# A change to a kernel

A Trainium2 kernel in raw Bass. Each change is traced through the code before it is run; then its result is given, and at the end why.

## The inputs

From the reference program:

~~~python
D_MODEL = 1024
BATCH = 1
SEQ = 256
DEPTH = 2
N_MIXERS = 3
CHUNK = 64
D_FF = 2816
LN_EPS = 1e-5
NORM_EPS = 1e-6
DN_ALPHA = (2 * DEPTH) ** 0.25
DN_BETA = (8 * DEPTH) ** -0.25
GLA_HEADS = 4
GLA_DK = D_MODEL // (2 * GLA_HEADS)
GLA_DV = D_MODEL // GLA_HEADS
GLA_KEY = GLA_HEADS * GLA_DK
GLA_VAL = GLA_HEADS * GLA_DV
GLA_RANK = 16
GLA_TAU = 16.0
GLA_SPLITS = (GLA_KEY, GLA_KEY, GLA_VAL, GLA_VAL, GLA_RANK)
RET_HEADS = 4
RET_DK = D_MODEL // RET_HEADS
RET_DV = 2 * D_MODEL // RET_HEADS
RET_KEY = RET_HEADS * RET_DK
RET_VAL = RET_HEADS * RET_DV
RET_SPLITS = (RET_KEY, RET_KEY, RET_VAL, RET_VAL)
ROPE_BASE = 10000.0
SSD_INNER = 2 * D_MODEL
SSD_HEADDIM = 64
SSD_HEADS = SSD_INNER // SSD_HEADDIM
SSD_GROUPS = 4
SSD_HPG = SSD_HEADS // SSD_GROUPS
SSD_STATE = 128
SSD_CONV = 4
SSD_CONV_DIM = SSD_INNER + 2 * SSD_GROUPS * SSD_STATE
SSD_SPLITS = (SSD_INNER, SSD_CONV_DIM, SSD_HEADS)
N_LAYERS_A = len(range(0, DEPTH, N_MIXERS))
DEPTH_2 = 1
HEAD_DIM = 64
def setup_inputs(seed=0):
    out = dict(first_inputs(seed))
    for name, value in second_inputs(seed + 1).items():
        if name != "x":
            out[name + "_2"] = value
    return out
def setup_inputs(seed=0):
    import zlib
    import numpy as np
    out = dict(_drawn_inputs(seed))
    spreads = {}
    factors = {'gla_b_gate': 5.616,
     'gla_norm_g': 8.0,
     'ret_norm_g': 24.624,
     'b_forget_2': 64.0,
     'ln1_b_2': 2.925,
     'ln2_b_2': 2.869}
    for name, (base, spread) in spreads.items():
        noise = np.random.default_rng([zlib.crc32(name.encode()), seed]).standard_normal(out[name].shape)
        drawn = base * np.exp(spread * noise) if base else spread * noise
        out[name] = __import__('jax').numpy.asarray(drawn.astype(out[name].dtype))
    for name, factor in factors.items():
        out[name] = (out[name] * factor).astype(out[name].dtype)
    return out
~~~

## The kernel

This version passes the check below. Parts that the changes do not touch are left out, as marked.

~~~python
from contextlib import ExitStack
import concourse.bass as bass
import numpy as np
from concourse import mybir
F32 = mybir.dt.float32
F32R = mybir.dt.float32r
U32 = mybir.dt.uint32
ALU = mybir.AluOpType
ACT = mybir.ActivationFunctionType
AX_X = mybir.AxisListType.X
P = 128
D = 1024
TOK = 256
TB = TOK // P
KC = D // P
NCOL = 512
TILE = 2048
POOL_COLS = 1024
# ... lines 19 to 33 left out
LN_EPS, NORM_EPS = 1e-5, 1e-6
# ... lines 35 to 52 left out
LAYER_STARTS = (N_FFN0, N_GLA, N_FFN1, N_FFN2, N_RET, N_FFN3, N_SEC, N_FF2, N_TILES)
def build(nc, io):
    ctx = ExitStack()
    with ctx:
        def sb(name, shape, dt=F32, where=ctx):
            return where.enter_context(nc.sbuf_tensor(name, shape, dt))
        def sem(name):
            return ctx.enter_context(nc.semaphore(name))
# ... lines 61 to 67 stand in the diff
        mv = sb("mean_var", [P, 8, 2])
        rstd = sb("rstd", [P, 8])
        minus_half = sb("minus_half", [P, 8])
        g_bg = sb("gla_b_gate", [P, GLA_HEADS])
        g_ss = sb("gla_sumsq", [P, 8])
        a_pick = sb("att_pick", [P, P], F32R)
        a_bf = sb("att_b_forget", [P, HEADS], F32)
# ... lines 75 to 78 left out
        w_hi = sb("weights_hi", [P, RING, TILE], F32R)
        w_lo = sb("weights_lo", [P, RING, TILE], F32R)
        raw = sb("weights_raw", [P, RING, TILE])
        x_both = sb("operand", [P, KC, 2, TOK], F32R)
        x_hi, x_lo = x_both[:, :, 0, :], x_both[:, :, 1, :]
        xn = sb("normalised", [P, TB, D])
        resid = sb("residual", [P, TB, D])
        ln_rows = sb("ln_rows", [P, 2, D])
        cst = sb("constants", [P, 4, P])
        ident, tri, later_of, ones = (cst[:, i, :] for i in range(4))
        squares = sb("squares", [P, D])
        bank = ctx.enter_context(nc.psum_tensor("psum", [P, 8, NCOL], F32))
        acc = bank[:, 0:4, :]
        work = bank[:, 4:8, :]
        x_turned = xn[:, :, :].rearrange("p b n -> p (b n)")
# ... lines 94 to 102 left out
        with ExitStack() as ph:
            g_qT = sb("gla_qT", [P, GLA_HEADS, TOK], F32, ph)
            g_kT = sb("gla_kT", [P, GLA_HEADS, TOK], F32, ph)
            g_v = sb("gla_v", [P, TB, D], F32, ph)
            g_r = sb("gla_r", [P, TB, D], F32, ph)
# ... lines 108 to 125 left out
        with ExitStack() as ph:
            r_qk = sb("ret_qkT", [P, 2, KC, TOK], F32, ph)
            r_v = sb("ret_v", [P, TB, 2 * D], F32R, ph)
            r_g = sb("ret_g", [P, TB, 2 * D], F32, ph)
# ... lines 130 to 142 left out
            r_sum = r_g[:, 0, 0:D].rearrange("p (j b t) -> p j b t", j=2, b=2)
# ... lines 144 to 146 left out
        with ExitStack() as ph:
# ... lines 148 to 176 left out
            sig = [as_pair(a_q[:, 1]), as_pair(a_k[:, 1]), squares[:, :].rearrange("p (t c) -> p t c", t=TB), a_v[:, 0]]
            gated = a_v[:, 1]
            merged = xn
        weight_loaded = [sem(f"weight_loaded{i}") for i in range(RING)]
        hi_split = sem("hi_split")
        piece_hi = sem("piece_hi")
        piece_split = sem("piece_split")
        lo_split = sem("lo_split")
        weights_used = sem("weights_used")
        pair_free = [sem("pair_free0"), sem("pair_free1")]
        x_loaded, ident_loaded = [sem("x_loaded0"), sem("x_loaded1")], sem("ident_loaded")
        warm_ready = sem("warm_ready")
        chunks_loaded = [sem(f"chunks_loaded{g}") for g in range(KC // 2)]
        quarter_loaded, half_loaded = [sem(f"quarter_loaded{k}") for k in range(3)], sem("half_loaded")
        x_hi_done, x_lo_done = sem("x_hi_done"), sem("x_lo_done")
        first_hi, first_lo = sem("first_hi"), sem("first_lo")
# ... lines 193 to 199 stand in the diff
        turned, turned_hi, operand_ready = sem("turned"), sem("turned_hi"), sem("operand_ready")
        silu_done, hid_done = sem("silu_done"), sem("hid_done")
        against_lo_copied, gate_summed, up_summed = sem("against_lo_copied"), sem("gate_summed"), sem("up_summed")
        hid_turned, hid_hi_done, hid_ready = sem("hid_turned"), sem("hid_hi_done"), sem("hid_ready")
        half_ready, wide_copied, last_gate_summed = sem("half_ready"), sem("wide_copied"), sem("last_gate_summed")
        dve_step, pool_step, act_step = sem("dve_step"), sem("pool_step"), sem("act_step")
        out_stored = sem("out_stored")
# ... lines 207 to 264 left out
        def _(sp):
            in_parts = lambda n, parts: io["weights"][n].rearrange("p n -> (p n)").rearrange("(k p n) -> k p n", k=parts, p=P)
            first_tile, second_tile = in_parts(0, 4), in_parts(1, 2)
            def load_chunks(g):
                sp.dma_start(x_turned[:, g * NCOL:(g + 1) * NCOL], io["x_turned"][g]).then_inc(chunks_loaded[g], 16)
            def load_quarter(k):
                sp.dma_start(raw[:, 0, k * NCOL:(k + 1) * NCOL], first_tile[k]).then_inc(quarter_loaded[k] if k < 3 else weight_loaded[0], 16)
# ... lines 272 to 278 left out
            sp.dma_start(raw[:, 1, 0:D], second_tile[0]).then_inc(half_loaded, 16)
            load_chunks(3)
            sp.dma_start(raw[:, 1, D:], second_tile[1]).then_inc(weight_loaded[1], 16)
# ... lines 282 to 284 left out
            with sp.Fori(0, rounds) as i:
                for n in range(RING, 2 * RING):
                    src = io["weights"][bass.ds(sp.snap(i * RING + n), 1)].rearrange("a p n -> (a p) n")
                    sp.wait_ge(lo_split, i * RING + (n - RING + 1))
                    sp.dma_start(raw[:, n % RING, :], src).then_inc(weight_loaded[n % RING], 16)
            for n in range(RING * (rounds + 1), N_TILES):
                sp.wait_ge(lo_split, n - RING + 1)
                sp.dma_start(raw[:, n % RING, :], io["weights"][n]).then_inc(weight_loaded[n % RING], 16)
            for tb in range(TB):
                for b in range(2):
                    cols = slice(b * NCOL, (b + 1) * NCOL)
                    sp.wait_ge(xn_ready, 4 * 7 + 2 * tb + b + 1)
                    sp.dma_start(io["out"][tb][:, cols], xn[:, tb, cols]).then_inc(out_stored, 16)
            sp.wait_ge(out_stored, 16 * 2 * TB)
        @block.gpsimd
        def _(pool):
            step = [0]
            def link(ins):
                step[0] += 1
                ins.then_inc(pool_step, 1)
                pool.wait_ge(pool_step, step[0])
            powers = [0]
            def inverse_root(out, n, var=None, scale=1.0, eps=0.0):
                powers[0] += 1
                pool.wait_ge(var_ready, powers[0])
# ... lines 310 to 317 stand in the diff
                pool.wait_ge(piece_hi, ln)
                nc.gpsimd.tensor_tensor(w_lo[:, s, 0:POOL_COLS], raw[:, s, 0:POOL_COLS], w_hi[:, s, 0:POOL_COLS].bitcast(F32),
                                        ALU.subtract).then_inc(piece_split, 1)
            def load_rows(ln):
                for j in range(2):
                    pool.dma_start(ln_rows[:, j, :], io["ln_rows"][2 * (ln - 1) + j:2 * (ln - 1) + j + 1, :]
                                   .to_broadcast([P, D])).then_inc(rows_loaded, 16)
            def residual(tb, alpha):
                nc.gpsimd.tensor_scalar(resid[:, tb, :], xn[:, tb, :], alpha, 0.0, ALU.mult, ALU.add).then_inc(resid_ready, 1)
            def layer_norm(ln):
                for tb in range(TB):
                    inverse_root(ln_rstd[:, tb:tb + 1], 1)
# ... lines 330 to 338 left out
            for tb in range(TB):
                pool.wait_ge(lo_split, 4 * tb + 8)
                pool.dma_start(xn[:, tb, :], io["x"][tb]).then_inc(x_loaded[tb], 16)
# ... lines 342 to 352 left out
            for u in range(4):
                for j in range(2):
# ... lines 355 to 358 left out
                    nc.gpsimd.tensor_tensor(qk[:, 0, :], by_cos[:, 0, :], by_sin[:, 1, :], ALU.subtract)
                    nc.gpsimd.tensor_tensor(qk[:, 1, :], by_sin[:, 0, :], by_cos[:, 1, :], ALU.add).then_inc(rope_done, 1)
            pool.wait_ge(ret_loaded, 32)
            def head_gain(h):
                pool.wait_ge(unit_copied, 3 + h)
                for tb in range(TB):
                    cols = slice(h * RET_DV, (h + 1) * RET_DV)
                    last = nc.gpsimd.tensor_tensor(r_g[:, tb, cols], r_g[:, tb, cols], r_gain, ALU.mult)
# ... lines 367 to 375 left out
            for br in range(2):
                for g, (tb, heads) in enumerate(groups):
                    pool.wait_ge(weight_ready, 3 * br + g + 1)
                    for h in heads:
                        p = a_p[:, h, block_cols(tb)]
                        last = nc.gpsimd.tensor_scalar(p, p, a_sum[:, tb, h:h + 1], 0.0, ALU.mult, ALU.add)
# ... lines 382 to 385 left out
        def _(act):
            step = [0]
            def link(ins):
                step[0] += 1
                ins.then_inc(act_step, 1)
                act.wait_ge(act_step, step[0])
            def split_hi(n, i=0, first_piece=False):
# ... lines 393 to 398 left out
                if first_piece:
                    nc.scalar.activation(w_hi[:, s, 0:POOL_COLS], raw[:, s, 0:POOL_COLS], ACT.Copy).then_inc(piece_hi, 1)
                whole = slice(POOL_COLS if first_piece else 0, 2 * D)
                nc.scalar.activation(w_hi[:, s, whole], raw[:, s, whole], ACT.Copy).then_inc(hi_split, 1)
# ... lines 403 to 408 left out
                    act.wait_ge(turned, turns[what] + 2 * tb + b + 1)
                    nc.scalar.activation(x_hi[:, 4 * b:4 * b + 4, tb * P:(tb + 1) * P],
                                         banks[:, b, :].rearrange("p (c t) -> p c t", c=4),
                                         ACT.Copy).then_inc(turned_hi, 1)
            def layer_norm(ln, end):
                for tb in range(TB):
                    act.wait_ge(mean_ready, 2 * (ln - 1) + tb + 1)
# ... lines 416 to 425 stand in the diff
                    if ln == 8:
                        continue
                    if tb == 0 and ln != 2:
                        split_hi(end)
                    if tb == 0 and ln == 2:
                        split_hi(end + 1, first_piece=True)
                    if tb == 1:
                        split_hi(end + 2)
                    rows_hi(f"ln{ln}", tb, block_acc(tb))
                    if tb == 0 and ln != 2:
                        split_hi(end + 1, first_piece=True)
# ... lines 437 to 476 left out
            def against_lo_half(what, half, n, banks, out, scale=1.0):
# ... lines 478 to 481 left out
                nc.scalar.activation(out, against_lo(banks), ACT.Copy, scale=scale).then_inc(wide_copied, 1)
            def unit(n, u, out, func=ACT.Copy, scale=1.0):
# ... lines 484 to 486 left out
                ins = nc.scalar.activation(out, src, func, scale=scale)
                ins.then_inc(pair_free[u % 2], 1)
                split_hi(n + 4)
            def quarter_hi_first(n, k):
                cols = slice(k * NCOL, (k + 1) * NCOL)
                act.wait_ge((half_loaded if k < 2 else weight_loaded[1]) if n else quarter_loaded[k] if k < 3 else weight_loaded[0], 16)
                nc.scalar.activation(w_hi[:, n, cols], raw[:, n, cols], ACT.Copy).then_inc(first_hi if k < 3 else hi_split, 1)
# ... lines 494 to 519 left out
            link(nc.scalar.activation(g_t[:, :, :], g_t[:, :, :], ACT.Exp))
            nc.scalar.activation(g_t[:, :, :], g_t[:, :, :], ACT.Ln, bias=1.0).then_inc(ln1p_ready, 1)
            unit(n + 4, 2, as_pair(g_qT[:, :, :]), scale=GLA_DK ** -0.5)
            act.wait_ge(cum_ready, 1)
            nc.scalar.activation(k_far, k_far, ACT.Exp, scale=1.0 / GLA_TAU)
            nc.scalar.activation(q_far, g_cum[:, :, P:TOK], ACT.Exp, scale=1.0 / GLA_TAU)
            nc.scalar.activation(g_up[:, :, :], g_mid[:, :, :], ACT.Exp, scale=1.0 / GLA_TAU)
            nc.scalar.activation(g_dn[:, :, :], g_mid[:, :, :], ACT.Exp, scale=-1.0 / GLA_TAU).then_inc(exp_ready, 1)
# ... lines 528 to 531 left out
            def gained_hi(tb, b):
                act.wait_ge(turned, turns["gla"] + 2 * b + tb + 1)
                for half in range(2):
                    last = nc.scalar.activation(x_hi[:, 4 * b + half:4 * b + 4:2, tb * P:(tb + 1) * P],
                                                pairs[b][:, tb, :].rearrange("p (c t) -> p c t", c=4)[:, half::2, :],
                                                ACT.Copy, scale=g_gain[:, half:half + 1])
                last.then_inc(turned_hi, 1)
            def gate_copied(u):
                act.wait_ge(pair_free[u % 2], u // 2 + 1)
                act.sem_inc(unit_copied, 1)
            def square_sums(tb):
                for h in range(GLA_HEADS):
                    act.wait_ge(gla_o, 2 * tb + h // 2 + 1)
                    src = acc[:, 2 * tb + h // 2, (h % 2) * GLA_DV:(h % 2 + 1) * GLA_DV]
                    link(nc.scalar.activation(g_junk[:, :], src, ACT.Square,
                                              accum_out=g_ss[:, 4 * tb + h:4 * tb + h + 1]))
                act.sem_inc(var_ready, 1)
# ... lines 549 to 582 left out
            act.dma_start(r_gain, io["ret_gain"].to_broadcast([P, RET_DV])).then_inc(ret_loaded, 16)
# ... lines 584 to 593 left out
            for u in range(8, 12):
# ... lines 595 to 600 left out
                act.sem_inc(unit_copied, 1)
# ... lines 602 to 613 left out
            act.dma_start(a_bf[:, :], io["b_forget"].to_broadcast([P, HEADS])).then_inc(att_loaded, 16)
            layer_norm(6, N_SEC)
            n = N_SEC
            def part(u, out, scale=1.0, mid=None):
# ... lines 618 to 621 left out
                nc.scalar.activation(out, pairs[u % 2], ACT.Copy, scale=scale).then_inc(pair_free[u % 2], 1)
            def halves(u, banks, out, scale=1.0, mid=None, late=None):
# ... lines 624 to 636 left out
            def copy_sums():
                act.wait_ge(cum_f, 1)
                nc.scalar.activation(a_c[:, :, :], acc[:, 1, 0:TB * HEADS].rearrange("p (t h) -> p t h", t=TB), ACT.Copy)
                nc.scalar.activation(a_cT[:, 0, :], acc[0:HEAD_DIM + HEADS, 0, 0:TOK], ACT.Copy, scale=-1.0).then_inc(cT_copied, 1)
            def softmax_exp(br, g):
                tb, heads = groups[g]
                act.wait_ge(max_ready, 3 * br + g + 1)
                for h in heads:
                    ins = nc.scalar.activation(a_p[:, h, block_cols(tb)], a_p[:, h, block_cols(tb)], ACT.Exp,
                                               bias=a_max[:, 1, tb, h:h + 1], accum_out=a_sum[:, tb, h:h + 1])
# ... lines 647 to 654 left out
            def stick_abs(r):
                rows = slice(4 * r, 4 * r + 4)
                act.wait_ge(sb_masked, r + 1)
                link(nc.scalar.activation(a_pt[:, rows, :], a_p[:, rows, :], ACT.Abs))
            def stick_small(r):
                rows = slice(4 * r, 4 * r + 4)
                link(nc.scalar.activation(a_pt[:, rows, :], a_pt[:, rows, :], ACT.Exp, scale=-1.0))
            def stick_ln(r):
                rows = slice(4 * r, 4 * r + 4)
                nc.scalar.activation(a_pt[:, rows, :], a_pt[:, rows, :], ACT.Ln, bias=1.0).then_inc(sb_ln, 1)
# ... lines 665 to 673 left out
            def gate(j):
# ... lines 675 to 682 left out
                act.sem_inc(sig_done, 1)
# ... lines 684 to 698 left out
            halves(1, (pairs[1], pairs[0]), a_qi[:, 0:4, :], mid=copy_small)
            split_hi(n + 6)
            act.wait_ge(lf_in, 1)
            link(nc.scalar.activation(a_lf[:, 1], a_lf[:, 1], ACT.Exp))
            nc.scalar.activation(a_lf[:, 1], a_lf[:, 1], ACT.Ln, bias=1.0).then_inc(lf_ln, 1)
            halves(2, (pairs[1], pairs[0]), a_qi[:, 4:8, :], mid=lambda: relu_dots(0), late=lambda: relu_dots(1))
# ... lines 705 to 719 left out
            halves(8, pairs, a_q[:, 0], HEAD_DIM ** -0.5)
            split_hi(n + 20)
            pt_copy(0, (0, 2))
            halves(9, pairs, a_k[:, 0], mid=lambda: pt_copy(0, (4, 6)))
# ... lines 724 to 801 left out
        def _(dve):
            step = [0]
            def mark(ins):
                step[0] += 1
                ins.then_inc(dve_step, 1)
                return step[0]
            def link(ins):
                dve.wait_ge(dve_step, mark(ins))
            def split_lo(n, i=0):
# ... lines 811 to 813 left out
                dve.wait_ge(hi_split, i * RING + (n + 1))
                nc.vector.tensor_tensor(w_lo[:, s, :], raw[:, s, :], w_hi[:, s, :].bitcast(F32),
                                        ALU.subtract).then_inc(lo_split, 1)
            def turn_lo(what, hi, lo, banks, swap=0):
                for b in banks:
                    dve.wait_ge(turned_hi, turns[what] + b + 1)
                    pair = lambda t: t[:, 2 * b:2 * b + 2, :]
                    nc.vector.tensor_tensor(pair(lo), two(work[:, (b + swap) % 4, :]), pair(hi).bitcast(F32),
                                            ALU.subtract).then_inc(operand_ready, 1)
            def rows_lo(what, tb, banks, which=(0, 1)):
                for b in which:
                    dve.wait_ge(turned_hi, turns[what] + 2 * tb + b + 1)
                    part = lambda t: t[:, 4 * b:4 * b + 4, tb * P:(tb + 1) * P]
                    nc.vector.tensor_tensor(part(x_lo), banks[:, b, :].rearrange("p (c t) -> p c t", c=4),
                                            part(x_hi).bitcast(F32), ALU.subtract).then_inc(operand_ready, 1)
# ... lines 829 to 847 stand in the diff
                    for b in range(2):
                        if (ln, tb, b) != (8, 1, 0):
                            evacuate(tb, b)
                        if held and (tb, b) == (1, 0):
                            rows_lo("ln2", 0, block_acc(0), (0,))
                    dve.wait_ge(evacuated, 4 * (ln - 1) + 2 * tb + 2)
                    sums = [row_sum[:, 2 * tb + b:2 * tb + b + 1] for b in range(2)]
# ... lines 855 to 897 stand in the diff
                        if not held or tb == 1:
                            rows_lo(f"ln{ln}", tb, block_acc(tb), (0,))
                        if tb == 1:
                            split_lo(end + 2)
                        if not held or tb == 1:
                            rows_lo(f"ln{ln}", tb, block_acc(tb), (1,))
            count = [0]
            def sum_half(what, half, banks, out, scale=1.0):
                dve.wait_ge(wide_copied, copied_value(what, half))
                return nc.vector.scalar_tensor_tensor(out=out, in0=against_hi(banks), scalar=scale, in1=out, op0=ALU.mult, op1=ALU.add)
            def ffn(n0, f):
                j0 = f * FFN_STEPS
                def hidden(j, up, i=0):
                    dve.wait_ge(silu_done, i * 3 + j + 1)
                    nc.vector.tensor_tensor(hid[:, 0:2, :], silu_g[:, :, :], up, ALU.mult).then_inc(hid_done, 1)
                def hidden_lo(j, slot, src, i=0):
                    dve.wait_ge(hid_hi_done, i * 3 + j + 1)
                    nc.vector.tensor_tensor(hid_lo[:, 2 * slot:2 * slot + 2, :], src,
                                            hid_hi[:, 2 * slot:2 * slot + 2, :].bitcast(F32),
                                            ALU.subtract).then_inc(hid_ready, 1)
# ... lines 918 to 930 left out
                def summed_step(j, i=0):
# ... lines 932 to 935 left out
                    for part, (at, banks) in enumerate(halves_of(j)):
                        dve.wait_ge(against_lo_copied, i * 6 + 2 * summed_before(f, j) + part + 1)
                        nc.vector.tensor_tensor(gate_up[:, at:at + 2, :], against_hi(banks), gate_up[:, at:at + 2, :],
                                                ALU.add).then_inc(up_summed if at else gate_summed, 1)
# ... lines 940 to 950 left out
            def quarter_lo_first(n, k):
                cols = slice(k * NCOL, (k + 1) * NCOL)
                dve.wait_ge(first_hi if k < 3 else hi_split, 3 * n + k + 1 if k < 3 else n + 1)
                nc.vector.tensor_tensor(w_lo[:, n, cols], raw[:, n, cols], w_hi[:, n, cols].bitcast(F32),
                                        ALU.subtract).then_inc(first_lo if k < 3 else lo_split, 1)
            def x_lo_first(g):
                dve.wait_ge(x_hi_done, g + 1)
                part = lambda t: t[:, 2 * g:2 * g + 2, :]
                nc.vector.tensor_tensor(part(x_lo), part(x_raw), part(x_hi).bitcast(F32), ALU.subtract).then_inc(x_lo_done, 1)
            nc.vector.memset(squares[:, 0:P], 1.0).then_inc(warm_ready, 1)
# ... lines 961 to 971 left out
            def tail_lo(lo, whole, hi, count):
                dve.wait_ge(tail_hi_done, count)
                nc.vector.tensor_tensor(lo[:, :, :], whole[:, :, :], hi[:, :, :].bitcast(F32), ALU.subtract).then_inc(tail_ready, 1)
# ... lines 975 to 977 left out
            nc.vector.tensor_tensor(second(g_tail_parts[:, :, :]), second(g_tail[:, :, :]), second(g_tail_parts[:, :, :]).bitcast(F32),
                                    ALU.subtract).then_inc(tail_ready, 1)
            split_lo(n + 3)
            split_lo(n + 4)
            link(nc.vector.memset(g_s[:, 0:TB, :, :], 0.0))
            split_lo(n + 5)
            dve.wait_ge(z_ready, 1)
            for h in range(GLA_HEADS):
                last = nc.vector.tensor_scalar(g_z[:, h, :], acc[:, h, 0:TOK], g_bg[:, h:h + 1], None, ALU.add)
            link(last)
            nc.vector.scalar_tensor_tensor(out=g_t[:, :, :], in0=g_z[:, :, :], scalar=-1.0, in1=g_z[:, :, :],
                                           op0=ALU.mult, op1=ALU.min).then_inc(naz_ready, 1)
            split_lo(n + 6)
            dve.wait_ge(ln1p_ready, 1)
            link(nc.vector.scalar_tensor_tensor(out=g_z[:, :, :], in0=g_z[:, :, :], scalar=0.0, in1=g_t[:, :, :],
                                                op0=ALU.min, op1=ALU.subtract))
            for h in range(GLA_HEADS):
                last = nc.vector.tensor_tensor_scan(g_cum[:, h, :], block_keep, g_z[:, h, :], 0.0, ALU.mult, ALU.add)
            link(last)
            cum_b = g_cum[:, :, :].rearrange("p h (b t) -> p (h b) t", t=P)
            nc.vector.tensor_tensor(k_far, g_cum[:, :, P - 1:P].to_broadcast([P, GLA_HEADS, P]), g_cum[:, :, 0:P], ALU.subtract)
            nc.vector.tensor_tensor(g_mid[:, :, :].rearrange("p h (b t) -> p (h b) t", t=P), cum_b,
                                    cum_b[:, :, CHUNK - 1:CHUNK].to_broadcast([P, TB * GLA_HEADS, P]),
                                    ALU.subtract).then_inc(cum_ready, 1)
# ... lines 1002 to 1006 left out
            nc.vector.tensor_tensor(k_far, g_kT[:, :, 0:P], k_far, ALU.mult)
            nc.vector.tensor_tensor(q_far, g_qT[:, :, P:TOK], q_far, ALU.mult)
            nc.vector.tensor_tensor(g_up[:, :, :], g_qT[:, :, :], g_up[:, :, :], ALU.mult)
            nc.vector.tensor_tensor(g_dn[:, :, :], g_kT[:, :, :], g_dn[:, :, :], ALU.mult).then_inc(dec_ready, 1)
# ... lines 1011 to 1016 left out
            def gated_output(tb):
# ... lines 1018 to 1021 left out
                for h in range(2, 4):
                    cols, src, root = head(h)
                    last = nc.vector.tensor_scalar(g_v[:, tb, cols], src, root, None, ALU.mult)
                mark(last)
                dve.wait_ge(unit_copied, 1)
                for h in range(2):
                    cols, src, root = head(h)
                    last = nc.vector.scalar_tensor_tensor(out=g_v[:, tb, cols], in0=src, scalar=root, in1=g_r[:, tb, cols],
                                                          op0=ALU.mult, op1=ALU.mult)
                last.then_inc(mixed, 1)
            def gated_rest():
                dve.wait_ge(dve_step, step[0])
                dve.wait_ge(unit_copied, 2)
                for tb in range(TB):
                    cols = slice(2 * GLA_DV, 4 * GLA_DV)
                    nc.vector.tensor_tensor(g_v[:, tb, cols], g_v[:, tb, cols], g_r[:, tb, cols], ALU.mult).then_inc(mixed, 1)
            def gained_lo(tb, b):
                dve.wait_ge(turned_hi, turns["gla"] + 2 * b + tb + 1)
                for half in range(2):
                    part = lambda t: t[:, 4 * b + half:4 * b + 4:2, tb * P:(tb + 1) * P]
                    last = nc.vector.scalar_tensor_tensor(
                        out=part(x_lo), in0=pairs[b][:, tb, :].rearrange("p (c t) -> p c t", c=4)[:, half::2, :],
                        scalar=g_gain[:, half:half + 1], in1=part(x_hi).bitcast(F32), op0=ALU.mult, op1=ALU.subtract)
# ... lines 1045 to 1063 left out
            def values_lo(u, copied):
                dve.wait_ge(pair_free[u % 2], copied)
                cols = slice(max(u - 4, 0) * NCOL, (max(u - 4, 0) + 1) * NCOL)
                nc.vector.tensor_tensor(v_lo[:, :, cols], pairs[u % 2], r_v[:, :, cols].bitcast(F32), ALU.subtract).then_inc(v_split, 1)
# ... lines 1068 to 1086 left out
            for u in range(5, 8):
# ... lines 1088 to 1091 left out
                if u == 6:
                    dve.wait_ge(rs_hi, 1)
                    nc.vector.tensor_tensor(s_lo, r_s, s_hi.bitcast(F32), ALU.subtract).then_inc(rs_split, 1)
                if u == 5:
                    for h in range(RET_HEADS):
                        dve.wait_ge(rs_ready, h + 1)
                        nc.vector.tensor_tensor(r_s[:, h, :], acc[:, h, 0:CAUSAL], decay[:, h, :],
                                                ALU.mult).then_inc(rs_decayed, 1)
# ... lines 1100 to 1108 left out
            def normed_output(tb):
# ... lines 1110 to 1117 left out
                dve.sem_inc(ret_normed, 1)
            def gated_head(h):
                dve.wait_ge(gate_ready, h + 1)
                cols = slice(h * RET_DV, (h + 1) * RET_DV)
                nc.vector.tensor_tensor(r_o[:, :, cols], r_o[:, :, cols], r_g[:, :, cols], ALU.mult).then_inc(mixed, 1)
            def quarter_lo(h):
                for b in range(2):
                    c = 4 * h + 2 * b
                    dve.wait_ge(turned_hi, turns["ret"] + 2 * h + b + 1)
                    nc.vector.tensor_tensor(r_lo[:, c:c + 2, :], two(quarter_pair[h][:, b, :]), ret_hi(c).bitcast(F32),
                                            ALU.subtract).then_inc(operand_ready, 1)
# ... lines 1129 to 1157 left out
            def index_scores(p):
# ... lines 1159 to 1172 left out
                dve.sem_inc(dots_used, 1)
# ... lines 1174 to 1178 left out
            def logits(br, g):
# ... lines 1180 to 1188 left out
                for h in heads:
                    b, i = h % 2, (h - heads[0]) // 2
                    src = acc[:, 2 * ((g + br) % 2) + b, i * width:(i + 1) * width]
                    last = nc.vector.tensor_tensor_reduce(
                        out=a_p[:, h, cols], in0=src, in1=a_p[:, h, cols] if br == 0 else causal[:, cols],
                        scale=1.0, scalar=-3.4e38, op0=ALU.add, op1=ALU.max, accum_out=a_max[:, 0, tb, h:h + 1])
                link(last)
                hs = slice(heads[0], heads[-1] + 1)
                if br == 0:
                    nc.vector.tensor_scalar(a_max[:, 1, tb, hs], a_max[:, 0, tb, hs], -1.0, None, ALU.mult).then_inc(max_ready, 1)
# ... lines 1199 to 1201 left out
                nc.vector.tensor_tensor(a_max[:, 1, tb, hs], a_c[:, tb, hs], a_max[:, 0, tb, hs], ALU.subtract).then_inc(max_ready, 1)
# ... lines 1203 to 1211 left out
            def out_lo(br):
                dve.wait_ge(o_hi_done, br + 1)
                part = lambda t: as_pair(t[:, 4 * br:4 * br + 4, :])
                nc.vector.tensor_tensor(part(a_ol), acc[:, 0:2, :], part(a_oh).bitcast(F32), ALU.subtract).then_inc(o_done, 1)
            strict4 = a_strict[:, :].rearrange("p (h c) -> p h c", h=1).to_broadcast([P, 4, CAUSAL])
            z = acc[:, 0:4, 0:CAUSAL]
            def stick_mask(r):
                dve.wait_ge(sb_z, r + 1)
                nc.vector.tensor_tensor(a_p[:, 4 * r:4 * r + 4, :], z, strict4, ALU.add).then_inc(sb_masked, 1)
# ... lines 1221 to 1225 left out
            def stick_logs(r):
                rows = slice(4 * r, 4 * r + 4)
                nc.vector.tensor_tensor(a_p[:, rows, :], a_pt[:, rows, :], a_p[:, rows, :], ALU.subtract).then_inc(sb_l, 1)
            def stick_lo(r):
                dve.wait_ge(sb_hi, r + 1)
                rows = slice(4 * r, 4 * r + 4)
                nc.vector.tensor_tensor(l_lo[:, rows, :], a_p[:, rows, :], l_hi[:, :, :].bitcast(F32), ALU.subtract).then_inc(sb_lo, 1)
            def stick_sum(r):
                dve.wait_ge(sb_later, r + 1)
                rows = slice(4 * r, 4 * r + 4)
                nc.vector.tensor_tensor(a_p[:, rows, :], a_pt[:, rows, :], z, ALU.add).then_inc(sb_t, 1)
            def gate_product(j):
# ... lines 1238 to 1243 left out
                dve.sem_inc(up_used, 1)
                dve.sem_inc(pair_free[u % 2], 1)
                if b:
                    link(nc.vector.tensor_tensor(dst, dst, gated, ALU.add))
                if b == 2:
                    dve.sem_inc(merged_ready, 1)
            tail_lo(a_tail_lo, a_tail, a_tail_hi, 2)
            def halves(u, half, out, scale=1.0):
                order = (1, 0) if u < 8 else (0, 1)
                sum_half(f"sec{u}", half, pairs[order[half]], out[:, 2 * half:2 * half + 2, :], scale).then_inc(pair_free[order[half]], 1)
# ... lines 1254 to 1259 left out
            nc.vector.scalar_tensor_tensor(out=a_lf[:, 1], in0=a_lf[:, 0], scalar=-1.0, in1=a_lf[:, 0],
                                           op0=ALU.mult, op1=ALU.min).then_inc(lf_in, 1)
# ... lines 1262 to 1285 left out
            nc.vector.scalar_tensor_tensor(out=a_cT[:, 1, :], in0=acc[0:HEAD_DIM + HEADS, 0, 0:TOK], scalar=-1.0,
                                           in1=a_cT[:, 0, :].bitcast(F32), op0=ALU.mult, op1=ALU.subtract).then_inc(cT_split, 1)
# ... lines 1288 to 1370 left out
            def square(j, up, i=0):
                dve.wait_ge(silu_done, i * 3 + j + 1)
                nc.vector.tensor_tensor(as_pair(hid[:, :, :]), as_pair(hid[:, :, :]), up, ALU.mult).then_inc(hid_done, 1)
            def summed_square(s, i=0):
                for part, (at, banks) in enumerate(wide_halves(s)):
                    dve.wait_ge(against_lo_copied, i * 6 + 2 * (summed_before(4, 1) + s - 1) + part + 1)
                    nc.vector.tensor_tensor(gate_up[:, at:at + 2, :], against_hi(banks), gate_up[:, at:at + 2, :],
                                            ALU.add).then_inc(up_summed if at else gate_summed, 1)
# ... lines 1379 to 1381 left out
                nc.vector.scalar_tensor_tensor(out=hid[:, :, :], in0=gate_up[:, :, :], scalar=0.0, in1=gate_up[:, :, :],
                                               op0=ALU.max, op1=ALU.mult).then_inc(hid_done, 1)
            def hidden2_lo(j, slot, src, i=0):
                dve.wait_ge(hid_hi_done, i * 3 + j + 1)
                part = lambda t: as_pair(t[:, 4 * slot:4 * slot + 4, :])
                nc.vector.tensor_tensor(part(hid_lo), src, part(hid_hi).bitcast(F32), ALU.subtract).then_inc(hid_ready, 1)
# ... lines 1388 to 1406 left out
        def _(pe):
# ... lines 1408 to 1426 left out
            def first_unit(n, out, what, turn_second):
                for tb in range(TB):
                    t = slice(tb * P, (tb + 1) * P)
                    for s in range(2):
                        slot = slot_of(n + s)
                        chunks = [(4 * s + k, slice(k * NCOL, (k + 1) * NCOL)) for k in range(4)]
                        def hi_by_hi():
                            pe.wait_ge(hi_split, n + s + 1)
# ... lines 1435 to 1444 left out
                        def hi_by_lo(last):
                            pe.wait_ge(lo_split, n + s + 1)
# ... lines 1447 to 1463 left out
            def tokens_unit(n, out, i=0, between={}):
                for s in range(2):
                    slot = slot_of(n + s)
                    pe.wait_ge(lo_split, i + (n + s + 1))
# ... lines 1468 to 1477 left out
            def features_unit(n, out, i=0, between={}):
                for s in range(2):
                    slot = slot_of(n + s)
                    pe.wait_ge(lo_split, i + (n + s + 1))
# ... lines 1482 to 1490 left out
            def features_both(n, banks, i=0, between=None):
                for s in range(2):
# ... lines 1493 to 1496 left out
                    pe.wait_ge(hi_split, i + (n + s + 1))
# ... lines 1498 to 1500 left out
                    pe.wait_ge(lo_split, i + (n + s + 1))
# ... lines 1502 to 1505 left out
            def features_halves(n, banks, before, what, plain_second=False, between={}):
                for half in range(2):
                    before[half]()
                    plain = half and plain_second
                    for s in range(2):
# ... lines 1511 to 1519 left out
                        else:
                            if not half:
                                pe.wait_ge(hi_split, n + s + 1)
# ... lines 1523 to 1527 left out
                            if not half:
                                pe.wait_ge(lo_split, n + s + 1)
# ... lines 1530 to 1536 left out
            def first_down(n, chunks, blocks, summed):
                slot = slot_of(n)
                pe.wait_ge(lo_split, n + 1)
# ... lines 1540 to 1549 left out
            def down(n, h_hi, h_lo, chunks, first, final, i=0, ready=None):
                slot = slot_of(n)
                pe.wait_ge(lo_split, i + (n + 1))
# ... lines 1553 to 1562 left out
            def block_product(n, ready, value, chunks, first=False, final=None, hooks={}):
                tiles = len(chunks) // 2
                for tb in range(TB):
# ... lines 1566 to 1570 left out
                    for j, (s, k, half) in enumerate(order):
                        slot = slot_of(n + s)
                        if j == 0 or s > max(at[0] for at in order[:j]):
                            pe.wait_ge(lo_split, n + s + 1)
# ... lines 1575 to 1631 left out
            def opening_unit(out):
# ... lines 1633 to 1637 left out
                def hi_by_hi(n, k):
                    pe.wait_ge(x_hi_done, 2 * n + k // 2 + 1)
                    pe.wait_ge(first_hi if k < 3 else hi_split, 3 * n + k + 1 if k < 3 else n + 1)
# ... lines 1641 to 1644 left out
                def hi_by_lo(n, k):
                    pe.wait_ge(first_lo if k < 3 else lo_split, 3 * n + k + 1 if k < 3 else n + 1)
# ... lines 1647 to 1899 left out
            def merge_unit(j, between={}):
# ... lines 1901 to 1908 left out
                pe.wait_ge(lo_split, m + 1)
# ... lines 1910 to 2055 left out
def _constants():
# ... lines 2057 to 2066 left out
    for h in range(RET_HEADS):
        gap = t[None, :] - t[:, None]
# ... lines 2069 to 2071 left out
    gap = np.concatenate([i[:, None] - i[None, :], P + i[:, None] - t[None, :]], 1)
    before = np.where(np.concatenate([i[:, None] < t[None, :], i[:, None] < i[None, :]], 1), 0.0, NEG)
# ... lines 2074 to 2110 left out
~~~

## The check

Each version is built for the chip and then run in the instruction-level simulator with its race detector on. The run must end, and the outputs must be finite and agree with the reference within bounds. A version can fail by a data race, a semaphore race, a deadlock, NaN or inf, wrong values, a read of memory that it has not written, or a refusal by the build. The simulator fills memory that was never written with NaN and refuses most reads of bytes that still belong to an earlier tile.

## Change 1, to the kernel above

~~~diff
--- before.py
+++ after.py
@@ -61,7 +61,6 @@
         row_sum = sb("row_sum", [P, 2 * TB])
         minus_mean = sb("minus_mean", [P, TB])
         scaled_mean = sb("scaled_mean", [P, TB, 2])
-        mean_shift = sb("mean_shift", [P, 2])
         moment = sb("moment", [P, TB, 4])
         ln_rstd = sb("ln_rstd", [P, TB])
         stats = sb("stats", [P, 8, 6])
@@ -193,7 +192,7 @@
         consts_loaded = sem("consts_loaded")
         acc_ready = sem("acc_ready")
         evacuated, mean_ready = sem("evacuated"), sem("mean_ready")
-        first_moment, surplus_ready = sem("first_moment"), sem("surplus_ready")
+        half_moment, surplus_ready = [sem(f"half_moment{b}") for b in range(2)], sem("surplus_ready")
         var_ready, rstd_ready = sem("var_ready"), sem("rstd_ready")
         xn_ready, resid_ready = sem("xn_ready"), sem("resid_ready")
         rows_loaded = sem("rows_loaded")
@@ -310,8 +309,6 @@
                 if var is not None:
                     link(nc.gpsimd.tensor_scalar(out, var, scale, eps, ALU.mult, ALU.add))
                 nc.gpsimd.tensor_tensor(out, out, minus_half[:, 0:n], ALU.pow).then_inc(rstd_ready, 1)
-            nc.gpsimd.memset(mean_shift[:, 0:1], (LN_EPS / NCOL) ** 0.5)
-            nc.gpsimd.memset(mean_shift[:, 1:2], 0.0)
             link(nc.gpsimd.memset(minus_half[:, :], -0.5))
             def split_lo_piece(n, ln):
                 s = slot_of(n)
@@ -416,10 +413,9 @@
                     for b in range(2):
                         cols = slice(b * NCOL, (b + 1) * NCOL)
                         act.wait_ge(evacuated, 4 * (ln - 1) + 2 * tb + b + 1)
-                        link(nc.scalar.activation(squares[:, cols], xn[:, tb, cols], ACT.Square, bias=scaled_mean[:, tb, b:b + 1],
-                                                  scale=D ** -0.5, accum_out=moment[:, tb, b:b + 1]))
-                        if b == 0:
-                            act.sem_inc(first_moment, 1)
+                        nc.scalar.activation(squares[:, cols], acc[:, 2 * tb + b, :], ACT.Square, bias=scaled_mean[:, tb, b:b + 1],
+                                             scale=D ** -0.5, accum_out=moment[:, tb, b:b + 1]).then_inc(half_moment[b], 1)
+                    act.wait_ge(half_moment[1], 2 * (ln - 1) + tb + 1)
                     act.wait_ge(surplus_ready, 2 * (ln - 1) + tb + 1)
                     nc.scalar.activation(ln_rstd[:, tb:tb + 1], moment[:, tb, 3:4], ACT.Identity, bias=moment[:, tb, 1:2],
                                          scale=-1.0).then_inc(var_ready, 1)
@@ -829,19 +825,18 @@
             def layer_norm(ln, end, scale):
                 dve.wait_ge(rows_loaded, 32 * ln)
                 def evacuate(tb, b):
-                    cols = slice(b * NCOL, (b + 1) * NCOL)
+                    cols, sums = slice(b * NCOL, (b + 1) * NCOL), row_sum[:, 2 * tb + b:2 * tb + b + 1]
                     if (tb, b) == (1, 1):
                         dve.wait_ge(weights_used, end)
                     else:
                         dve.wait_ge(acc_ready, 3 * (ln - 1) + 2 * tb + b + 1)
                     nc.vector.scalar_tensor_tensor(
-                        out=xn[:, tb, cols], in0=acc[:, 2 * tb + b, :], scalar=scale, in1=resid[:, tb, cols],
-                        op0=ALU.mult, op1=ALU.add, accum_out=row_sum[:, 2 * tb + b:2 * tb + b + 1]).then_inc(evacuated, 1)
+                        out=acc[:, 2 * tb + b, :], in0=acc[:, 2 * tb + b, :], scalar=scale, in1=resid[:, tb, cols],
+                        op0=ALU.mult, op1=ALU.add, accum_out=sums).then_inc(evacuated, 1)
                     if b == 0:
                         dve.wait_ge(evacuated, 4 * (ln - 1) + 2 * tb + 1)
-                        nc.vector.scalar_tensor_tensor(
-                            out=scaled_mean[:, tb, :], in0=row_sum[:, 2 * tb:2 * tb + 1].to_broadcast([P, 2]), scalar=-2 * D ** -1.5,
-                            in1=mean_shift[:, :], op0=ALU.mult, op1=ALU.add).then_inc(mean_ready, 1)
+                        nc.vector.tensor_scalar(scaled_mean[:, tb, 0:1], sums, -2 * D ** -1.5, (LN_EPS / NCOL) ** 0.5, ALU.mult, ALU.add)
+                        nc.vector.tensor_scalar(scaled_mean[:, tb, 1:2], sums, -2 * D ** -1.5, None, ALU.mult).then_inc(mean_ready, 1)
                 for tb in range(TB):
                     dve.wait_ge(resid_ready, 2 * (ln - 1) + tb + 1)
                     held = ln == 2
@@ -855,43 +850,40 @@
                     gap = moment[:, tb, 2:3]
                     nc.vector.tensor_scalar(gap, sums[1], sums[0], 1.0 / D, ALU.subtract, ALU.mult)
                     link(nc.vector.tensor_scalar(minus_mean[:, tb:tb + 1], sums[0], sums[1], -1.0 / D, ALU.add, ALU.mult))
-                    dve.wait_ge(first_moment, 2 * (ln - 1) + tb + 1)
-                    nc.vector.scalar_tensor_tensor(out=moment[:, tb, 3:4], in0=gap, scalar=gap, in1=moment[:, tb, 0:1],
-                                                   op0=ALU.mult, op1=ALU.subtract).then_inc(surplus_ready, 1)
-                    halves = [slice(b * NCOL, (b + 1) * NCOL) for b in range(2)]
-                    def centre(cols):
-                        link(nc.vector.scalar_tensor_tensor(
-                            out=resid[:, tb, cols], in0=xn[:, tb, cols], scalar=minus_mean[:, tb:tb + 1],
-                            in1=ln_rows[:, 0, cols], op0=ALU.add, op1=ALU.mult))
-                    def normalise(cols):
+                    dve.wait_ge(half_moment[0], 2 * (ln - 1) + tb + 1)
+                    nc.vector.tensor_scalar(moment[:, tb, 3:4], gap, gap, moment[:, tb, 0:1], ALU.mult, ALU.subtract).then_inc(surplus_ready, 1)
+                    def centre(b):
+                        return mark(nc.vector.scalar_tensor_tensor(
+                            out=acc[:, 2 * tb + b, :], in0=acc[:, 2 * tb + b, :], scalar=minus_mean[:, tb:tb + 1],
+                            in1=ln_rows[:, 0, b * NCOL:(b + 1) * NCOL], op0=ALU.add, op1=ALU.mult))
+                    def normalise(b):
+                        cols = slice(b * NCOL, (b + 1) * NCOL)
                         nc.vector.scalar_tensor_tensor(
-                            out=xn[:, tb, cols], in0=resid[:, tb, cols], scalar=ln_rstd[:, tb:tb + 1],
+                            out=xn[:, tb, cols], in0=acc[:, 2 * tb + b, :], scalar=ln_rstd[:, tb:tb + 1],
                             in1=ln_rows[:, 1, cols], op0=ALU.mult, op1=ALU.add).then_inc(xn_ready, 1)
-                    apart = ln < 8 and tb == 1
                     def split_lo_rest(cols):
                         s = slot_of(end + 1)
                         return nc.vector.tensor_tensor(w_lo[:, s, cols], raw[:, s, cols], w_hi[:, s, cols].bitcast(F32), ALU.subtract)
                     if held and tb == 1:
                         dve.wait_ge(hi_split, end + 2)
                         split_lo_rest(slice(POOL_COLS, POOL_COLS + NCOL))
-                    centre(halves[0] if apart else slice(0, D))
+                    centre(0)
                     if held and tb == 1:
                         rows_lo("ln2", 0, block_acc(0), (1,))
-                    elif ln < 8 and tb == 1:
-                        dve.wait_ge(hi_split, end + 2)
-                        split_lo_rest(slice(POOL_COLS, POOL_COLS + NCOL))
+                    dve.wait_ge(half_moment[1], 2 * (ln - 1) + tb + 1)
+                    centred = centre(1)
                     if ln == 8 and tb == 0:
                         dve.wait_ge(resid_ready, 2 * ln)
                         evacuate(1, 0)
                     count[0] += 1
                     dve.wait_ge(rstd_ready, count[0])
-                    normalise(halves[0])
+                    dve.wait_ge(dve_step, centred)
+                    normalise(0)
                     if ln < 8 and tb == 1:
+                        dve.wait_ge(hi_split, end + 2)
                         dve.wait_ge(piece_split, ln)
-                        split_lo_rest(slice(POOL_COLS + NCOL, TILE)).then_inc(lo_split, 1)
-                    if apart:
-                        centre(halves[1])
-                    normalise(halves[1])
+                        split_lo_rest(slice(POOL_COLS + (NCOL if held else 0), TILE)).then_inc(lo_split, 1)
+                    normalise(1)
                     if ln < 8:
                         if tb == 0 and ln != 2:
                             split_lo(end)
~~~

### Trace

1. The hunks, in order.
- Hunk 1 removes SBUF `mean_shift`.
- Hunk 2 replaces semaphore `first_moment` by `half_moment[0]` and `half_moment[1]`.
- Hunk 3 removes the two GpSimd memsets of `mean_shift`.
- Hunk 4: the ScalarE Square reads PSUM `acc[:, 2*tb+b, :]` instead of `xn`, and increments `half_moment[b]` in place of `link` and `sem_inc`. ScalarE then waits on `half_moment[1]`.
- Hunk 5: `evacuate` writes in place into bank `2*tb+b`. `scaled_mean` comes from two `tensor_scalar`s, and only the second increments `mean_ready`.
- Hunk 6: `moment[:, tb, 3:4]` comes from a `tensor_scalar`. `centre` works in place in PSUM, per bank. `normalise` reads PSUM. The `w_lo` rest is regrouped, with its `hi_split` wait moved.

2. Removed names. The only printed readers of `mean_shift` and `first_moment` go in hunks 5 and 6. The `link` on the `minus_half` memset stays. No wait goes with the memsets.

3. Operand legality. Each new `scalar_tensor_tensor` has one PSUM tensor input (`acc`) and one SBUF input (`resid` or `ln_rows`). The Trainium skill, "PSUM — Partial Sum Buffer", allows VectorE at most one tensor input from PSUM, and requires 4-byte PSUM writes. `bank` is F32. The two pointer scalars `gap` and `moment[:, tb, 0:1]` are both fp32. ScalarE may read PSUM. Legal.

4. Values. Column 0 of `scaled_mean` is `sums * (-2 * D**-1.5) + (LN_EPS/NCOL)**0.5` and column 1 lacks the shift, matching the two removed memsets. `moment[3]` is `gap*gap - moment[0]` in both forms. `centre` gives (x − mean)·gain and `normalise` gives ·rstd + bias. `acc` holds the same fp32 numbers that `xn` and then `resid` held.

5. `scaled_mean[:, tb, 0:1]` has no increment of its own. Can ScalarE read it before it is written? ScalarE waits `mean_ready >= 2*(ln-1)+tb+1`, raised by the next VectorE instruction. The same page calls the VectorE queue strict FIFO and says an engine-attached update fires on completion. The increment on the later instruction follows both writes. Both reads of `sums` come behind `dve.wait_ge(evacuated, 4*(ln-1)+2*tb+1)`.

6. New semaphore counts. Each `half_moment[b]` gains 1 per (ln, tb), from one instruction. For ln=1, tb=0 both waits ask for 1. For ln=4, tb=1 they ask for 8, and for ln=8, tb=1 for 16, the final value. The Square precedes the `continue` for ln=8, so the count holds. One producer in order means each wait has a single meaning.

7. Bank sharing for ln=1, tb=0. That page says two engines on one bank and quadrant at once raise a collision, reads included.
- VectorE writes bank 0 (evacuated=1), then bank 1 (evacuated=2).
- ScalarE reads bank 0 after mean_ready ≥ 1 and evacuated ≥ 1, while VectorE may be on bank 1, a different bank.
- ScalarE reads bank 1 after evacuated ≥ 2.
- `centre(0)` rewrites bank 0 after `half_moment[0] >= 1`, so the ScalarE read is finished.
- `centre(1)` follows `half_moment[1] >= 1`.
- For tb=1 the same lines apply to banks 2 and 3, with values 3, 4 and 2.
Each bank passes from VectorE to ScalarE and back through a wait.

8. Same-engine read after write. The Trainium skill, "VectorE: DVE Perf Modes", warns that two consecutive VectorE ops need a semaphore for a read after write.
- `centre(b)` reads what `evacuate` wrote: `dve.wait_ge(evacuated, 4*(ln-1)+2*tb+2)` precedes it.
- `normalise` reads what `centre` wrote: `dve.wait_ge(dve_step, centred)` waits for the mark of `centre(1)`. The mark of `centre(0)` is one lower on the same counter, so reaching `centred` needs both increments.
- `gap` and `minus_mean` sit behind the retained `link`. `moment[0]` sits behind `half_moment[0]`.
- On ScalarE the Identity reads `moment[:, tb, 1:2]` as bias after the new `act.wait_ge(half_moment[1], …)`, which replaces the dropped `link`. It reads `moment[3]` after `surplus_ready`.

9. `squares` without links. The two Squares of a block write disjoint halves. The tb=1 Square rewrites columns 0:512 after ScalarE has waited on `half_moment[1]` for tb=0. That increment comes from the later of the two tb=0 Squares on a FIFO queue. The rewrite is ordered.

10. Longer life of `acc`. VectorE now uses banks `2*tb` and `2*tb+1` until `normalise`. Can TensorE write there earlier? ScalarE and VectorE read the turned rows from `block_acc(tb)` after `turned`. A turn needs the normalised `xn`, which `xn_ready` signals from `normalise(b)`. That same instruction is the last VectorE access to bank `2*tb+b`. If half b is turned into bank `2*tb+b`, its `xn_ready` frees that bank. `block_acc` and the TensorE waits are in the omitted lines.

11. The held case, ln=2. `rows_lo("ln2", 0, block_acc(0), …)` reads the block 0 banks between the tb=1 ops on banks 2 and 3. ScalarE's `rows_hi` for tb=0 precedes it through `turned_hi`. ScalarE's tb=1 Squares touch only banks 2 and 3. No bank is shared at once.

12. The case ln=8. `evacuate(1, 0)` runs inside tb=0, writing bank 2 while `centre(1)` concerns bank 1. It raises evacuated to 31 and mean_ready to 16. ScalarE reaches tb=1 after its Identity and squares bank 2 while VectorE normalises from banks 0 and 1. `centre(0)` for tb=1 waits for `half_moment[0] >= 16`. The output DMA still waits on `xn_ready` 29 to 32, and `xn` is written only by `normalise`.

13. `w_lo` coverage for slot `end+1`. GpSimd writes 0:1024.
- Held: 1024:1536 first, then 1536:2048 with the `lo_split` increment.
- Otherwise one op covers 1024:2048.
`lo_split` still gains one per norm. Both pieces follow `hi_split >= end+2`. ScalarE issues `split_hi(end + 1, first_piece=True)` during tb=0, before anything that depends on VectorE's tb=1.

14. Deadlock. The new VectorE wait on `half_moment[1]` needs the second Square, which needs `mean_ready` and `evacuated`. VectorE has issued both already. ScalarE's wait on `surplus_ready` is met by an instruction issued before `centre(0)`. For held tb=1 the `turned_hi` wait precedes it as before and depends on ScalarE's tb=0 work. No cycle forms.

15. `resid` and `xn` hazards. GpSimd's `residual` rewrites `resid` from the normalised `xn`; its waits are omitted. VectorE's last read of `resid` is now earlier, in `evacuate`. The overwrite of `xn` moves later, and `resid_ready` still precedes it.

16. Weighing. No printed line gives a certain fault. The riskiest new access is `centre(b)` rewriting a bank that ScalarE reads, closed by `dve.wait_ge(half_moment[b], 2 * (ln - 1) + tb + 1)`. The remaining exposure is a TensorE write into an `acc` bank before `normalise` finishes, decided in omitted lines, and it would show as a race. The version is expected to pass.

Verdict before the run: it passes the check (chance of passing: 77 in 100).

### Result

The version passed the check. It also gave the right result on a Trainium2 chip.

## Why change 1 passed

A near version failed with a data race:

~~~text
PsumBankConflict: PSUM bank conflict (core 0): DVE READ(psum) and the earlier Activation READ(psum) both use PSUM bank 1, partitions 0-31, and nothing orders them: the earlier instruction is Activation instruction #91 and engine DVE is only synchronized with Activation instructions through #90.
Prior Instruction I-514 : ACT Activation wait:S[evacuated]>=2 out=[dt.float32@squares_set+512:[[1024, 128], [1, 512]], dt.float32@moment_set+1:[[8, 128], [1, 1]]] in=[dt.float32@psum_set+512:[[4096, 128], [1, 512]], dt.float32@scaled_mean_set+1:[[4, 128], [1, 1]], 0.03125, 0] func=ActivationFunctionType.Square  update:S[act_step]++1
[cut]
~~~

From that version to this one:

~~~diff
--- before.py
+++ after.py
@@ -193,5 +193,5 @@
         acc_ready = sem("acc_ready")
         evacuated, mean_ready = sem("evacuated"), sem("mean_ready")
-        first_moment, surplus_ready = sem("first_moment"), sem("surplus_ready")
+        half_moment, surplus_ready = [sem(f"half_moment{b}") for b in range(2)], sem("surplus_ready")
         var_ready, rstd_ready = sem("var_ready"), sem("rstd_ready")
         xn_ready, resid_ready = sem("xn_ready"), sem("resid_ready")
@@ -414,8 +414,7 @@
                         cols = slice(b * NCOL, (b + 1) * NCOL)
                         act.wait_ge(evacuated, 4 * (ln - 1) + 2 * tb + b + 1)
-                        link(nc.scalar.activation(squares[:, cols], acc[:, 2 * tb + b, :], ACT.Square, bias=scaled_mean[:, tb, b:b + 1],
-                                                  scale=D ** -0.5, accum_out=moment[:, tb, b:b + 1]))
-                        if b == 0:
-                            act.sem_inc(first_moment, 1)
+                        nc.scalar.activation(squares[:, cols], acc[:, 2 * tb + b, :], ACT.Square, bias=scaled_mean[:, tb, b:b + 1],
+                                             scale=D ** -0.5, accum_out=moment[:, tb, b:b + 1]).then_inc(half_moment[b], 1)
+                    act.wait_ge(half_moment[1], 2 * (ln - 1) + tb + 1)
                     act.wait_ge(surplus_ready, 2 * (ln - 1) + tb + 1)
                     nc.scalar.activation(ln_rstd[:, tb:tb + 1], moment[:, tb, 3:4], ACT.Identity, bias=moment[:, tb, 1:2],
@@ -852,5 +851,5 @@
                     nc.vector.tensor_scalar(gap, sums[1], sums[0], 1.0 / D, ALU.subtract, ALU.mult)
                     link(nc.vector.tensor_scalar(minus_mean[:, tb:tb + 1], sums[0], sums[1], -1.0 / D, ALU.add, ALU.mult))
-                    dve.wait_ge(first_moment, 2 * (ln - 1) + tb + 1)
+                    dve.wait_ge(half_moment[0], 2 * (ln - 1) + tb + 1)
                     nc.vector.tensor_scalar(moment[:, tb, 3:4], gap, gap, moment[:, tb, 0:1], ALU.mult, ALU.subtract).then_inc(surplus_ready, 1)
                     def centre(b):
@@ -872,4 +871,5 @@
                     if held and tb == 1:
                         rows_lo("ln2", 0, block_acc(0), (1,))
+                    dve.wait_ge(half_moment[1], 2 * (ln - 1) + tb + 1)
                     centred = centre(1)
                     if ln == 8 and tb == 0:
~~~

The change keeps the pre-norm rows in PSUM, so ScalarE's Square and VectorE's `centre` and `normalise` now use the same banks of `acc`. The rule comes from the Trainium skill, "PSUM — Partial Sum Buffer": two engines on one bank and quadrant at once raise `PSUM_COLLISION`, a read against a read included. Each bank therefore needs a wait between the Square and VectorE's next access.

Bank `2*tb` has `dve.wait_ge(half_moment[0], 2 * (ln - 1) + tb + 1)`. Bank `2*tb+1` is the weak place, closed by `dve.wait_ge(half_moment[1], 2 * (ln - 1) + tb + 1)` ahead of `centred = centre(1)`.

The near version lacks that wait. Its second Square updates only `act_step`, as I-514 shows: it waits for `evacuated` ≥ 2 and reads `psum_set+512`, bank 1, so ln=1, tb=0, b=1. The message says VectorE was synchronized with ScalarE only through #90, while the Square is #91. `first_moment` is raised only after b=0. The VectorE instruction is cut from the message. By the printed code it is `centre(1)`, VectorE's next access to bank 1 after `evacuate`; `normalise(1)` follows `rstd_ready`.

In the kernel before the change the Square read `xn` in SBUF and `centre` wrote `resid`, so the two shared no bank and `first_moment` was enough.

The trace in hindsight. Step 7 decided it: it handed each bank from VectorE to ScalarE and back, and named `half_moment[1]` as the guard of `centre(1)`, the wait the near version lacks. Step 16 named it as the riskiest access. Step 12 is wrong as written to say that `xn` is written only by `normalise`. That holds only inside `layer_norm`: the `x_turned` loads and GpSimd's DMA of `io["x"]` also write `xn`, and `merged` is the same tensor. Step 13's one `lo_split` increment per norm counts only this piece and holds only for ln < 8. Neither slip bears on the result.

Step 10 rested on left-out lines (`block_acc` and the TensorE waits), and so did step 15 (GpSimd's waits before `residual`). Step 11 assumed that `block_acc(0)` means banks 0 and 1. The clean run settles these for the simulator's race detector: no unordered TensorE write into `acc` and no `resid` race was reported. The chip run gave the right result.

To carry over. When a change moves a tile that ScalarE and VectorE both use from SBUF into PSUM, go through the banks one at a time and find, for each, a wait that proves the other engine's last access to that bank complete. A signal that covers only the first bank leaves the second unordered, and two reads collide as well.
